# A change to a kernel

A Trainium2 kernel in Tile for eight cores. Each change is traced through the code before it is run; then its result is given, and at the end why.

## The inputs

From the reference program:

~~~python
D_MODEL = 1024
BATCH = 1
SEQ = 512
DEPTH = 1
HEAD_DIM = 64
NORM_EPS = 1e-6
RWKV_HEADS = 8
RWKV_WIDTH = RWKV_HEADS * HEAD_DIM
LORA_DECAY = 64
LORA_AAA = 64
LORA_GATE = 128
RWKV_COLS = 3 * RWKV_WIDTH + LORA_DECAY + LORA_AAA + LORA_GATE
RWKV_SPLITS = (RWKV_WIDTH, 2 * RWKV_WIDTH, 3 * RWKV_WIDTH,
               3 * RWKV_WIDTH + LORA_DECAY, 3 * RWKV_WIDTH + LORA_DECAY + LORA_AAA)
RWKV_GN_EPS = 64e-5
CONV_WIDTH = 512
CONV_K = 3
CONV_COLS = 3 * CONV_WIDTH
ATTN_GROUPS = ((128, 1), (512, 4), (2048, 16))
HEADS_PER_GROUP = 4
ATTN_HEADS = HEADS_PER_GROUP * len(ATTN_GROUPS)
ATTN_WIDTH = ATTN_HEADS * HEAD_DIM
ATTN_COLS = 3 * ATTN_WIDTH
ATTN_OUT_WIDTH = HEADS_PER_GROUP * HEAD_DIM
ALIBI_MAX_EXP = 8.0
N_BRANCH = 3
GATE_COLS = N_BRANCH * D_MODEL
IN_COLS = RWKV_COLS + CONV_COLS + ATTN_COLS + GATE_COLS
IN_SPLITS = (RWKV_COLS, RWKV_COLS + CONV_COLS, RWKV_COLS + CONV_COLS + ATTN_COLS)
D_FF = ((8 * D_MODEL + 767) // 768) * 256
~~~

The reference program's inputs, by name, type and shape, before any split over the cores:

~~~text
x: bfloat16 [1, 512, 1024]
norm_mix_pre: bfloat16 [1, 1024]
norm_mix_post: bfloat16 [1, 1024]
norm_ffn_pre: bfloat16 [1, 1024]
norm_ffn_post: bfloat16 [1, 1024]
w_in: bfloat16 [1, 1024, 8704]
rwkv_mu: bfloat16 [1, 1792]
rwkv_w0: bfloat16 [1, 512]
rwkv_w_up: bfloat16 [1, 64, 512]
rwkv_a0: bfloat16 [1, 512]
rwkv_a_up: bfloat16 [1, 64, 512]
rwkv_g_up: bfloat16 [1, 128, 512]
rwkv_k_k: bfloat16 [1, 512]
rwkv_k_a: bfloat16 [1, 512]
rwkv_r_k: bfloat16 [1, 8, 64]
rwkv_ln_w: bfloat16 [1, 512]
rwkv_ln_b: bfloat16 [1, 512]
conv_w: bfloat16 [1, 3, 512]
w_branch: bfloat16 [1, 1280, 1024]
w_out: bfloat16 [1, 1024, 1024]
w_ffn_in: bfloat16 [1, 1024, 5632]
w_ffn_out: bfloat16 [1, 2816, 1024]
~~~

## The kernel

This version passes the check below. Parts that the changes do not touch are left out, as marked.

~~~python
import math
import ml_dtypes
import numpy as np
import concourse.bass as bass
from concourse import mybir
from concourse.replica_groups import get_cc_xor_peer_info
BF = mybir.dt.bfloat16
F32 = mybir.dt.float32
ACT = mybir.ActivationFunctionType
OP = mybir.AluOpType
AX = mybir.AxisListType
GROUPS = [list(range(8))]
OFF_CONV, OFF_ATT, OFF_GATE = 1792, 3328, 5632
PAD = 16
def input_shard_spec():
    ax = ("core_a", "core_b", "hbm")
    return {
        "x": (None, ax, None),
        "rwkv_w0": (None, ax),
        "rwkv_a0": (None, ax),
# ... lines 21 to 31 left out
def _tables():
# ... lines 33 to 36 left out
    for lv in range(7):
        b = 1 << lv
        m = (r // (2 * b) == c // (2 * b)) & (r % (2 * b) >= b) & (c % (2 * b) < b)
        mats.append(m.T if lv else m)
# ... lines 41 to 55 left out
    for pid in range(8):
# ... lines 57 to 59 left out
        for g in range(3):
# ... lines 61 to 65 left out
            if g == 0:
                ki, kp = (np.arange(512) // 4) * 4.0, np.arange(512) % 4
                ko = 768
            else:
                ki, kp = qi, qp
# ... lines 71 to 77 left out
            aug[pid, 3:6, ko:ko + n] = kp
# ... lines 79 to 81 left out
def kernel(tc, ins, outs):
    nc = tc.nc
    x, w_in, out = ins["x"], ins["w_in"], outs[0]
# ... lines 85 to 89 left out
    G, SP = nc.gpsimd, nc.sync
    vp = nc.vector.partition_id()
    jv = nc.vector.snap((vp % 2) * 2)
    NOSYNC = mybir.DependencyInfo(mybir.DependencyClass.NoSync, mybir.DependencyReason.DATA)
    class InOrder:
        def __init__(self, eng):
            self.eng, self.last = eng, None
        def __getattr__(self, name):
            f = getattr(self.eng, name)
            def call(*a, **kw):
                i = f(*a, **kw)
                if self.last is not None:
                    tc.add_manual_dep(i.ins, self.last.ins.name, NOSYNC, reason="issue order")
# ... lines 103 to 105 left out
    V, S, T = InOrder(nc.vector), InOrder(nc.scalar), InOrder(nc.tensor)
# ... lines 107 to 112 left out
    ):
        cur = [sb]
        def mk(shape, dt, name, **kw):
            return cur[0].tile(shape, dt, name=name, **kw)
        def mkp(shape, dt, name, **kw):
            return sb.tile(shape, dt, name=name, **kw)
        def bank(tag, shape=(128, 512), dt=F32, name="pt"):
            return ps.tile(list(shape), dt, name=name, tag=tag, bufs={"A": 4, "B": 2, "C": 2}[tag])
        mm, tr = T.matmul, T.transpose
        pending, extra, owed, held = [], [], [0], set()
# ... lines 123 to 128 left out
        def fill(n, ev=1):
            owed[0] = min(owed[0], 0) + n
            fresh = set()
            while owed[0] > 0:
                for lst, k in ((pending, 0), (extra, 0), (extra, 1)):
                    if len(lst) > k and lst[k] not in fresh and (ev > 0 or lst[k] not in held):
                        break
                else:
                    short.append((int(owed[0]), len(pending), len(extra)))
                    return
                g = lst[k]
                if g in held:
                    held.discard(g)
                    ev -= 1
                n = advance(lst, k)
                if n is None:
                    held.add(g)
                    fresh.add(g)
                elif n is True:
                    fresh.add(g)
                else:
                    owed[0] -= n
        short = []
        def require(g):
            while g in extra:
                held.discard(extra[0])
                advance(extra)
        def need(g):
            for lst in (pending, extra):
# ... lines 158 to 169 left out
        SP.dma_start(out=x_own[:], in_=x[0])
# ... lines 171 to 173 left out
        for n, nm in enumerate(["norm_mix_pre", "norm_mix_post", "norm_ffn_pre", "norm_ffn_post"]):
            (SP if n % 2 else nc.scalar).dma_start(out=gn[n * 8:(n + 1) * 8, :], in_=ins[nm][0].rearrange("(k p) -> k p", p=128))
        SP.dma_start(out=w_lora[:], in_=w_in[0, :, 1536:1792].rearrange("(k p) c -> p k c", p=128))
        pid = SP.partition_id()
        hd = SP.snap(pid // 2)
        jj = SP.snap(pid % 2)
        for n in range(3):
            SP.dma_start(out=w_rkv[:, :, n], in_=w_in[0, :, bass.ds(pid * 64 + n * 512, 64)].rearrange("(k p) c -> p k c", p=128))
        mu_b = mk([128, 3, 64], BF, "mu_b")
        SP.dma_start(out=mu_b[:], in_=ins["rwkv_mu"][:, 0:1536].rearrange("o (n c) -> o n c", n=3)[:, :, bass.ds(pid * 64, 64)]
                     .to_broadcast([128, 3, 64]))
        mu_c = mk([128, 2], BF, "mu_c")
        SP.dma_start(out=mu_c[:], in_=ins["rwkv_mu"][0, 1536:1792].rearrange("(n p) -> p n", n=2))
        ident, sut, sui = cbf[:, 0], cbf[:, 1], cbf[:, 2]
        w_za = mk([128, 128], BF, "w_za")
# ... lines 189 to 197 stand in the diff
            nm = ["rwkv_k_k", "rwkv_k_a", "rwkv_r_k", "rwkv_ln_w", "rwkv_ln_b"][n]
            src = ins[nm][0] if nm == "rwkv_r_k" else ins[nm][:]
            return SP.dma_start(out=prm[:, n, :], in_=src.to_broadcast([128, 64]))
        param(0)
        param(1)
        mhalf = mkp([128, 4], F32, "mhalf")
        G.memset(mhalf[:], -0.5)
        ones_bf = mkp([128, 128], BF, "ones_bf")
        G.memset(ones_bf[:], 1.0)
        ones_f = mkp([128, 128], F32, "ones_f")
        G.memset(ones_f[:], 1.0)
        Hs = [mk([128, 4, PAD + 512], BF, f"H{n}") for n in range(2)]
        for n in range(2):
            G.memset(Hs[n][:, :, 0:PAD], 0.0)
# ... lines 212 to 214 left out
        G.memset(Z[:, :, 0:PAD], 0.0)
# ... lines 216 to 220 left out
        V.tensor_copy(out=identf[:], in_=ident[0:64, 0:64])
        tp = bank("A", (128, 8, 64), BF)
        for k in range(8):
            tr(tp[:, k], x_own[:, k * 128:(k + 1) * 128], ident[0:64, 0:64])
        gps = bank("A", (128, 32), BF)
        tr(gps[:], gn[:], ident[0:32, 0:32])
        gcol = mkp([128, 32], F32, "gcol")
        def gb(n):
            return gcol[:, n * 8:(n + 1) * 8].unsqueeze(2).to_broadcast([128, 8, 64])
        ssa = mk([64, 1], F32, "ssa")
        V.tensor_tensor(ssa[:], ss0[:, 0:1], ss0[:, 1:2], OP.add)
        ssb0 = mk([64, 1], F32, "ssb0")
        V.tensor_scalar(ssb0[:], ssa[:], 1.0 / 1024, 1e-6, OP.mult, OP.add)
        rs0 = mk([64, 1], F32, "rs0")
        G.tensor_tensor(rs0[:], ssb0[:], mhalf[0:64, 0:1], OP.pow)
        xT = mkp([128, 8, 64], BF, "xT")
        S.copy(xT[:], tp[:])
        V.tensor_copy(out=gcol[:], in_=gps[:])
        xg0 = mk([128, 8, 64], F32, "xg0")
        V.tensor_tensor(xg0[:], tp[:], gb(0), OP.mult)
        def bcast_rows(rr, name):
            dgr = mk([64, 64], F32, name + "_dg")
            V.tensor_scalar(dgr[:], identf[:], rr, None, OP.mult)
            prb = bank("B", (128, 64))
# ... lines 245 to 248 left out
        V.tensor_tensor(h_own[:], xg0[:], rb0[:].unsqueeze(1).to_broadcast([128, 8, 64]), OP.mult)
# ... lines 250 to 257 left out
        zl = bank("A", (128, 2, 64))
# ... lines 259 to 262 left out
        S.copy(z_own[:], zl[:])
# ... lines 264 to 268 left out
        tc.add_manual_dep(gather_h(1).ins, z_sent.ins.name, NOSYNC, reason="issue order")
        def warm(n):
            pw = bank("A")
            for _ in range(n):
                mm(pw[:, 0:128], lhsT=ones_bf[:], rhs=ones_bf[:], start=True, stop=True, skip_group_check=True)
        warm(14)
        gsq = mkp([128, 8, 3], BF, "gsq")
        V.tensor_copy(out=gsq[:, :, 0], in_=ones_bf[:, 0:8])
        gsf = mkp([128, 8], F32, "gsf")
        V.tensor_tensor(gsf[:], gcol[:, 8:16], gcol[:, 8:16], OP.mult)
        V.tensor_copy(out=gsq[:, :, 1], in_=gsf[:])
# ... lines 280 to 283 left out
        G.tensor_tensor(xsq[:], xT[:], xT[:], OP.mult)
        xg = mkp([128, 8, 64], F32, "xg")
        G.tensor_tensor(xg[:], xT[:], gb(2), OP.mult)
        xg1 = mkp([128, 8, 64], F32, "xg1")
        G.tensor_tensor(xg1[:], xT[:], gb(1), OP.mult)
        sA = mkp([64, 1], F32, "sA")
        halves = mkp([64, NQ], F32, "halves")
        G.memset(halves[:], 0.0)
        for q in range(NQ):
            G.memset(halves[q * TQ:(q + 1) * TQ, q:q + 1], 1.0)
        ident32 = mkp([64, 64], F32, "ident32")
        V.tensor_scalar(ident32[:], identf[:], 32.0, None, OP.mult)
        mu_f = mk([128, 2], F32, "mu_f")
        V.tensor_copy(out=mu_f[:], in_=mu_c[:])
        omu = mk([128, 2], F32, "omu")
        V.tensor_scalar(omu[:], mu_f[:], -1.0, 1.0, OP.mult, OP.add)
        wr_f = w_rkv[:].rearrange("p k n c -> p k (n c)")
        for q in range(2):
# ... lines 302 to 307 stand in the diff
            d = SP.dma_start(out=out_, in_=in_)
            tc.add_manual_dep(d.ins, seen_i.ins.name, SYNC, reason="behind the gather")
        def cols(off, n):
            return w_in[0, :, bass.ds(off, n)].rearrange("(k p) c -> p k c", p=128)
        late(cf[:], d_cf[:, 0:386])
        late(cbf[:, 4:10], d_cbf[:, 4:10])
        w_xk = mk([128, 8, 2, 64], BF, "w_xk")
        late(w_xk[:, :, 0], cols(pid * 64 + (OFF_CONV + 1024), 64))
        late(w_xk[:, :, 1], cols(hd * 64 + (OFF_ATT + 768), 64))
        for n in range(2, 5):
# ... lines 318 to 322 left out
        SP.dma_start(out=g_up[:], in_=ins["rwkv_g_up"][0])
        w_gate = mk([128, 8, 3, 128], BF, "w_gate")
        late(w_gate[:, :, 1, :], cols(pid * 128 + (OFF_GATE + 1024), 128))
        w_att = mk([128, 8, 8, 64], BF, "w_att")
        for s, (sec, g) in enumerate([(0, 0), (0, 1), (0, 2), (1, 1), (1, 2), (2, 0), (2, 1), (2, 2)]):
            late(w_att[:, :, s, :], cols(hd * 64 + (OFF_ATT + sec * 768 + g * 256), 64))
# ... lines 329 to 331 left out
        k12 = mk([76, 2, 256], BF, "kT12")
        k0 = mk([76, 512], BF, "kT0")
        for t_, lo, hi in ((q1_[64:76].rearrange("p a b -> p (a b)"), 0, 768), (k0[64:76], 768, 1280),
                           (k12[64:76].rearrange("p a b -> p (a b)"), 1280, 1792)):
            late(t_, d_aug[bass.ds(pid, 1), :, lo:hi].rearrange("o p f -> (o p) f"))
        cvw_b = mk([64, 3], BF, "cvw_b")
        SP.dma_start(out=cvw_b[:], in_=ins["conv_w"][0].rearrange("n c -> c n"))
# ... lines 339 to 345 left out
        w_br = mkp([128, 10, 1024], BF, "w_br")
        late(w_br[:, 4:10], ins["w_branch"][0, 512:1280].rearrange("(k p) c -> p k c", p=128))
        late(w_br[:, 0:4], ins["w_branch"][0, 0:512].rearrange("(k p) c -> p k c", p=128))
        w_o = mkp([128, 8, 1024], BF, "w_o")
        late(w_o[:], ins["w_out"][0].rearrange("(k p) c -> p k c", p=128))
        def Hc(k, c, sh=0):
            return Hk(k)[:, PAD - sh + c * 128:PAD - sh + (c + 1) * 128]
        def mb(m, n=2):
            return m.unsqueeze(1).to_broadcast([128, n, 128])
        def bc(ap, n=2):
            return ap.unsqueeze(1).to_broadcast([128, n, 64])
        def bc2(ap):
            return ap.unsqueeze(2).to_broadcast([128, 2, 64])
        tts = [[mk([128, 2, 2, 128], BF, f"tt{n}_{c}") for c in range(2)] for n in range(2)]
        lts = [mk([128, 2, 128], BF, f"lt{c}") for c in range(2)]
        lms = [[mk([128, 2, 2, 128], BF, f"lm{n}_{c}") for c in range(2)] for n in range(3)]
        hsel = mk([128, 8, 2, 128], BF, "hsel")
# ... lines 363 to 369 stand in the diff
        yc_r = mk([64, 8, 32], BF, "yc_r")
        gtr = [mkp([128, 8, 64], BF, f"gtr{n}") for n in range(3)]
        def a2a(dst, src, pat, name):
            with tc.collective(replica_groups=GROUPS, shared_outs=[dst[:]], sems=1, stream=name) as cc:
                (rv,) = cc.sems
                inc = cc.remote_dma_broadcast_einops(dst[:], src[:], remote_sem=rv, rearrange=pat)
                cc.wait_inc(rv, inc, acquire=[dst[:]])
        def g_x():
            px = bank("A")
            for k in range(8):
                mm(px[:], lhsT=w_xk[:, k].rearrange("p a b -> p (a b)"), rhs=Hk(k)[:, PAD:], start=k == 0, stop=k == 7)
                yield 512
            yield None
            S.copy(k0[0:64], px[64:128])
            S.copy(xcs[:], px[0:64])
        def g_qk():
            pq = bank("A", (128, 2, 256))
            for n in range(2):
                for k in range(8):
                    mm(pq[:, n], lhsT=w_att[:, k, 2 * n:2 * n + 2].rearrange("p a b -> p (a b)"), rhs=hs_(k),
                       start=(n == 0 and k == 0), stop=(n == 1 and k == 7))
                    yield 256
            yield None
            S.activation(q1_[0:64, 0], pq[0:64, 0], ACT.Copy, scale=0.125)
# ... lines 394 to 405 stand in the diff
                for k in range(8):
                    mm(pv[:, c], lhsT=Hc(k, c), rhs=w_att[:, k, 5], start=(c == 0 and k == 0), stop=False)
                    yield 64
            for pp in range(2):
                for k in range(8):
# ... lines 411 to 417 stand in the diff
            sl = slice(pp * 128, (pp + 1) * 128)
            sA = bank("CA"[pp])
            sB = bank("CB"[pp])
            for g in range(3):
                n = 512 if g == 0 else 128
                o = sA[:] if g == 0 else sB[:, 128 * g - 128:128 * g]
                kt = k0[:] if g == 0 else k12[:, g - 1, sl]
                mo = 0 if g == 0 else 384 + 128 * g
                mm(o, lhsT=ident, rhs=amask[:, pp, mo:mo + n], start=g < 2, stop=False)
# ... lines 427 to 429 left out
            nm = mk([128, 3], F32, f"nm{pp}")
# ... lines 431 to 433 left out
            pe = pes[pp] = mk([128, 768], BF, f"pe{pp}")
            l_ = mk([128, 2], F32, f"l{pp}")
            S.activation(pe[:, 0:512], sA[:], ACT.Exp, bias=nm[:, 2:3], accum_out=l_[:, 0:1])
            S.activation(pe[:, 512:768], sB[:, 0:256], ACT.Exp, bias=nm[:, 2:3], accum_out=l_[:, 1:2])
            rls[pp] = l_
        def g_div(pp, wait):
# ... lines 440 to 442 left out
            rl = mk([128, 2], F32, f"rl{pp}")
            V.tensor_tensor(rl[:, 0:1], rls[pp][:, 0:1], rls[pp][:, 1:2], OP.add)
            V.reciprocal(rl[:, 1:2], rl[:, 0:1])
            dgs[pp] = mk([128, 128], BF, f"dg{pp}")
            V.tensor_scalar(dgs[pp][:], ident, rl[:, 1:2], None, OP.mult)
            yield True
        yc_v = yc_s[:].rearrange("p s (w q) -> p s w q", q=2)
        ptss = [None, None]
        def g_pt(pp):
            pts = ptss[pp] = mk([128, 6, 128], BF, f"pts{pp}")
            for lo, hi in ((0, 4), (4, 6)):
                pt_ps = bank("A", (128, 4, 128))
                for n in range(lo, hi):
                    mm(pt_ps[:, n - lo], lhsT=pes[pp][:, n * 128:(n + 1) * 128], rhs=dgs[pp][:], start=n == lo, stop=n == hi - 1)
                if lo == 0:
                    S.copy(pts[:, lo:hi], pt_ps[:, 0:hi - lo])
                else:
                    V.tensor_copy(out=pts[:, lo:hi], in_=pt_ps[:, 0:hi - lo])
                yield 128 * (hi - lo)
        def g_py(pp, wait):
# ... lines 463 to 473 stand in the diff
        def g_conv():
            cvw = mk([64, 3], F32, "cvw")
            V.tensor_copy(out=cvw[:], in_=cvw_b[:])
            u = mk([64, 514], F32, "u")
            G.memset(u[:, 0:2], 0.0)
            require(gx)
            p1 = bank("A")
            for k in range(8):
                mm(p1[:], lhsT=w_conv[:, k].rearrange("p a b -> p (a b)"), rhs=Hk(k)[:, PAD:], start=k == 0, stop=k == 7)
# ... lines 483 to 485 left out
            S.copy(bsb[:], p1[64:128])
# ... lines 487 to 492 left out
            G.tensor_tensor(v1[:], v1[:], v2[:], OP.add)
# ... lines 494 to 496 left out
            G.tensor_tensor(v1[:], v1[:], v3[:], OP.add)
            G.tensor_tensor(yb_s[:], v1[:].rearrange("p (s t) -> p s t", s=8),
                            bsb[:].rearrange("p (s t) -> p s t", s=8), OP.mult)
            a2a(yb_r, yb_s, "R p S t -> S p R t", "yb")
        def g_gate(n):
            pg = bank("A")
# ... lines 503 to 509 left out
            G.tensor_scalar(gts[:], tgt[:].rearrange("p (s t) -> p s t", s=8), 0.5, 0.5, OP.mult, OP.add)
            a2a(gtr[n], gts, "R p S t -> S p R t", f"gate{n}")
        def g_sq():
            pA = bank("A", (64, 1))
            for k in range(8):
                mm(pA[:], lhsT=xsq[:, k], rhs=ones_bf[:, 0:1], start=k == 0, stop=k == 7)
            yield 256
            yield None
            V.tensor_scalar(sA[:], pA[:], 1024e-6, None, OP.add)
# ... lines 519 to 522 left out
        lmx = [mk([128, 512], F32, f"lmix{n}") for n in range(2)]
        def shift_mix(n, rows_, dst):
            V.scalar_tensor_tensor(dst, Z[rows_, n, PAD - 1:PAD + 511], mu_f[rows_, n:n + 1], lmx[n][rows_], OP.mult, OP.add)
        late_gate = []
        gsb = mk([128, 4, 64], F32, "gsb")
        def g_g():
            gtm = bank("A", (128, 4, 64))
            for c in range(4):
                mm(gtm[:, c], lhsT=late_gate[0][:, c * 128:(c + 1) * 128], rhs=g_up[:], start=c == 0, stop=c == 3)
            yield 256
            yield None
            S.copy(gsb[:], gtm[:])
        rkvs = mk([128, 4, 192], F32, "rkvs")
        kk0 = mk([128, 4, 64], F32, "kk0")
        kksq = mk([128, 4, 64], F32, "kksq")
        kks = mk([128, 4], F32, "kks")
        kksm = mk([128, 4], F32, "kksm")
# ... lines 540 to 550 stand in the diff
                hf, c2 = c // 2, c % 2
                if prs[hf] is None:
                    prs[hf] = bank("B", (128, 2, 256))
                pr = prs[hf]
                for k in ks:
                    mm(pr[:, c2, 0:192], lhsT=Hc(k, c), rhs=wr_f[:, k], start=(c2 == 0 and k == 0), stop=False)
                    yield 192
                    mm(pr[:, c2, 0:192], lhsT=Hc(k, c, 1), rhs=w2[:, k], start=False, stop=(c2 == 1 and k == 7))
                    yield 192
        def kk_norm(hf):
            h2s = slice(hf * 2, hf * 2 + 2)
            pr = prs[hf]
            V.tensor_tensor(kk0[:, h2s], pr[:, :, 64:128], bc(prm[:, 0]), OP.mult)
            S.activation(kksq[:, h2s], kk0[:, h2s], ACT.Square)
            V.tensor_reduce(kks[:, h2s], kksq[:, h2s], AX.X, OP.add)
            V.tensor_scalar(kksm[:, h2s], kks[:, h2s], 1e-12, None, OP.max)
            G.tensor_tensor(kinv[:, h2s], kksm[:, h2s], mhalf[:, 0:2], OP.pow)
        def kk_scale(hf):
# ... lines 569 to 576 stand in the diff
        lwa = mk([128, 512], BF, "lwa")
        lx0 = mk([64, 512], F32, "lx0")
        shift_mix(0, slice(0, 64), lx0[:])
        S.activation(lwa[0:64], lx0[:], ACT.Tanh)
        shift_mix(0, slice(64, 128), lwa[64:128])
        for pp in range(2):
            for n in range(2):
                V.tensor_copy(out=hsel[:, n * 4:n * 4 + 4, pp], in_=Hs[n][:, :, bass.ds(jv + (PAD + pp), 128, step=4)])
        owed[0] = 0
# ... lines 586 to 592 stand in the diff
        S.activation(tz[:], za_ps[:], ACT.Tanh, scale=0.5)
        lw = mk([128, 4, 64], F32R, "lw")
        cdec = -0.5 * math.exp(-0.5)
        V.tensor_scalar(lw[:], tz[:, :, 0:64], 1.0, cdec, OP.add, OP.mult)
        need(rk[2])
        kk_norm(0)
        a_ = mk([128, 4, 64], F32, "a_")
        V.tensor_scalar(a_[:], tz[:, :, 64:128], 0.5, 0.5, OP.mult, OP.add)
        cum = bank("A", (128, 2, 4, 64))
        mm(cum[:, 1], lhsT=cf[:, 128:256].bitcast(F32R), rhs=lw[:], start=True, stop=False)
        mm(cum[:, 0], lhsT=cf[:, 0:128].bitcast(F32R), rhs=lw[:], start=False, stop=True)
        eie = mk([128, 2, 4, 64], F32, "eie")
        eni = mk([128, 4, 64], F32, "eni")
        S.activation(eie[:, 1], cum[:, 1], ACT.Exp)
        S.activation(eni[:], cum[:, 0], ACT.Exp, scale=-1.0)
        kka = mk([128, 4, 64], F32, "kka")
        V.tensor_tensor(kka[:], a_[:], eni[:], OP.mult)
        kk_scale(0)
        S.activation(lmx[1][:], Z[:, 1, PAD:], ACT.Copy, scale=omu[:, 1:2])
        lx1 = lmx[0]
        S.activation(lx1[:], Z[:, 1, PAD - 1:PAD + 511], ACT.Copy, scale=mu_f[:, 1:2])
        need(rk[3])
        zcs, plts = [None, None], [None, None]
        def z_mul(lv, hf):
            zs = mk([128, 2, 128], BF, f"zs{lv}_{hf}", tag=f"zs{hf}", bufs=2)
            V.tensor_tensor(zs[:], zcs[hf][:], mb(cbf[:, 3]), OP.mult)
# ... lines 619 to 629 stand in the diff
                c = hf * 2 + c2
                mm(zcs[hf][:, c2], lhsT=cm[:, 0, c], rhs=cm[:, 1, c], start=c2 == 0, stop=c2 == 1)
            plts[hf] = bank("A", (128, 2, 128))
            for c2 in range(2):
# ... lines 634 to 639 stand in the diff
        kan = mk([128, 4, 64], F32, "kan")
        G.tensor_scalar(kan[:], a_[:], -1.0, None, OP.add)
        G.tensor_tensor(kan[:], kan[:], bc(prm[:, 1], 4), OP.mult)
        def g_kr():
# ... lines 644 to 651 stand in the diff
            V.tensor_scalar(vmean[:], vsum[:], 1.0 / 64, None, OP.mult)
# ... lines 653 to 666 stand in the diff
            for n, (li, ri, msk) in enumerate([(2, 0, sut), (1, 3, sui), (2, 3, sui)]):
                pm = bank("A", (128, 4, 128))
                for c in range(4):
                    mm(pm[:, c], lhsT=cm[:, li, c], rhs=cm[:, ri, c], start=c == 0, stop=c == 3)
                    yield 128
                yield None
                V.tensor_tensor(mpq[:, n], pm[:], mb(msk, 4), OP.mult)
        def g_mv():
            yield True
            pmv = bank("A", (128, 4, 64))
            for c in range(4):
# ... lines 678 to 684 stand in the diff
        mixed = [mkp([128, 8, 64], F32, f"mixed{n}") for n in range(2)]
        mix01 = mkp([128, 8, 64], BF, "mix01")
        mix2 = mkp([128, 8, 64], BF, "mix2")
        pos = []
# ... lines 689 to 699 stand in the diff
                pos.extend(bank("B", (128, 4, 64)) for _ in range(2))
            order = [(m, k) for m in range(8) for k in range(8)] if last else [(m, k) for k in range(8) for m in range(8)]
            for m, k in order:
                mm(pos[m // 4][:, m % 4], lhsT=w_o[:, k, m * 128:(m + 1) * 128], rhs=src[:, k],
                   start=(first and m % 4 == 0 and k == 0), stop=(last and m % 4 == 3 and k == 7))
                yield 64
        def g_mix():
            for _ in range(3):
                yield True
            require(gates[0])
            pb1 = bank("A", (128, 8, 64))
            yield from g_branch(pb1, 4, 8)
# ... lines 712 to 738 stand in the diff
            for c2 in range(2):
                tcur = tts[(lv + 1) % 2][hf][:, c2]
                mm(zc[:, c2], lhsT=lms[(lv - 1) // 2][hf][:, (lv - 1) % 2, c2], rhs=tcur[:, 0], start=c2 == 0, stop=c2 == 1)
            zz[hf] = mk([128, 2, 128], BF, f"zs{lv}_{hf}", tag=f"zs{hf}", bufs=2)
            if hf == 0:
                S.copy(zz[hf][:], zc[:])
            else:
                V.tensor_copy(out=zz[hf][:], in_=zc[:])
        def u_step(hf, lv):
            dst = tts[lv % 2]
            for c2 in range(2):
                told = tts[(lv + 1) % 2][hf][:, c2, 1] if lv else ident
                if lv < 6:
                    mm(tps[hf][:, c2, 0], lhsT=told, rhs=zz[hf][:, c2], start=False, stop=False, skip_group_check=True)
                mm(tps[hf][:, c2, 1], lhsT=zz[hf][:, c2], rhs=told, start=False, stop=c2 == 1, skip_group_check=True)
            lo = 0 if lv < 6 else 1
            if hf == 0:
                S.copy(dst[hf][:, :, lo:2], tps[hf][:, :, lo:2])
            else:
                V.tensor_copy(out=dst[hf][:, :, lo:2], in_=tps[hf][:, :, lo:2])
        def t_init(hf):
            tps[hf] = bank("B", (128, 2, 2, 128))
            mm(tps[hf][:].rearrange("p c n s -> p (c n) s"), lhsT=ident, rhs=ident.unsqueeze(1).to_broadcast([128, 4, 128]),
               start=True, stop=False, skip_group_check=True)
        gram_l(0)
        zz[0] = z_mul(0, 0)
        levels(0)
        fill(1600, 0)
        t_init(0)
        kk_scale(1)
        u_step(0, 0)
        fill(3500)
        z_step(0, 1)
        fill(500)
# ... lines 773 to 782 stand in the diff
        for c in range(4):
            mm(dps[:, c], lhsT=lw[:, c].bitcast(F32), rhs=cf[:, 384:386], start=c == 0, stop=c == 3)
        dd = mk([64, 4, 2], F32, "dd")
        S.activation(dd[:], dps[:], ACT.Exp)
        V.tensor_tensor(fsc[:], dd[:, 0:3, 0], dd[:, 1:4, 1], OP.mult)
        sgl = mk([128, 512], BF, "sgl")
        for i in range(5):
            z_step(0, i + 2)
            if i == 1:
                S.activation(lmx[1][:], lx1[:], ACT.Tanh, scale=0.5)
                G.tensor_scalar(sgl[:], lmx[1][:], 0.5, 0.5, OP.mult, OP.add)
                late_gate.append(sgl)
                pending.append(w_g)
            u_step(1, i)
            fill(1100, 1)
            u_step(0, i + 2)
# ... lines 799 to 815 stand in the diff
        ypss = [None] * 2
# ... lines 817 to 841 stand in the diff
                mm(yps[:, c2], lhsT=mpq[:, 2, hf * 2 + c2], rhs=v_tm[:, hf * 2 + c2], start=c2 == 0, stop=False)
            for c2 in range(2):
                mm(yps[:, c2], lhsT=mpq[:, 1, hf * 2 + c2], rhs=wu[:, hf * 2 + c2, 64:128], start=False, stop=False)
        def y_outer(c, stop):
            mm(ypss[c // 2][:, c % 2], lhsT=ft[:, c - 1], rhs=st[:, c - 1], start=False, stop=stop)
        def y_norm(hf):
            h2s = slice(hf * 2, hf * 2 + 2)
            S.activation(ysq[:, h2s], ypss[hf][:], ACT.Square)
            V.tensor_reduce(yvar[:, h2s], ysq[:, h2s], AX.X, OP.add)
            V.tensor_scalar(yvt[:, h2s], yvar[:, h2s], 1.0 / 64, 64e-5, OP.mult, OP.add)
            V.tensor_tensor(yl[:, h2s], ypss[hf][:], lng[:, h2s], OP.mult)
            G.tensor_tensor(yrs[:, h2s], yvt[:, h2s], mhalf[:, 0:2], OP.pow)
        def y_out(hf):
            h2s = slice(hf * 2, hf * 2 + 2)
# ... lines 856 to 865 stand in the diff
        b2 = mk([128, 4, 64], F32, "b2", tag="bb", bufs=2)
        G.tensor_tensor(b2[:], b1[:], kp[:], OP.mult)
        bs = mk([128, 4], F32, "bs")
        V.tensor_reduce(bs[:], b2[:], AX.X, OP.add)
        b3 = mk([128, 4, 64], F32, "b3", tag="bb", bufs=2)
        G.tensor_tensor(b3[:], rkvs[:, :, 128:192], bs[:].unsqueeze(2).to_broadcast([128, 4, 64]), OP.mult)
        b4 = mk([128, 4, 64], F32, "b4", tag="bb", bufs=2)
        G.tensor_tensor(b4[:], b3[:], bc(prm[:, 4], 4), OP.add)
        solve(0)
        u_step(1, 5)
        need(w_g)
        G.tensor_tensor(bong[:], b4[:], gsb[:], OP.mult)
        G.tensor_tensor(lng[:], gsb[:], bc(prm[:, 3], 4), OP.mult)
        fill(1000, 2)
        z_step(1, 6)
        state(0)
        fill(500, 0)
        carry(1, [1])
        fill(600, 1)
# ... lines 885 to 887 left out
        fill(900, 1)
        solve(1)
        y_outer(1, True)
        fill(900, 0)
# ... lines 892 to 894 left out
        fill(900, 0)
# ... lines 896 to 898 left out
        fill(900, 0)
        y_outer(3, True)
        y_t(0)
        fill(700, 0)
        y_norm(1)
        require(conv)
        pending += [g_score(0), g_score(1), g_div(0, 3), g_pt(0), g_div(1, 0), g_pt(1), g_py(0, 1), g_py(1, 0)]
        fill(1400, 2)
        y_out(1)
        fill(1400, 2)
        fill(1200, 2)
        y_t(1)
        ya_r = mk([64, 8, 64], BF, "ya_r")
        a2a(ya_r, ya_s, "R p S t -> S p R t", "ya")
        to_yt(yt[:, 4:8], yb_r)
        extra.append(g_mix())
        while pending or extra:
            fill(1200, 3)
        print("SHORT", short)
        for b in range(2):
            for j in range(2):
                src = yc_r[:].rearrange("p (h b j) (w q) -> p h b j w q", b=2, j=2, q=2)
                dst = yt[b * 64:(b + 1) * 64, 8:10].rearrange("p h (w j q) -> p h w j q", j=2, q=2)
                V.tensor_copy(out=dst[:, :, :, j], in_=src[:, :, b, j])
        pb2 = bank("A", (128, 8, 64))
# ... lines 924 to 926 left out
        for _ in g_branch(pb2, 8, 10):
            pass
        V.tensor_tensor(mix2[:], pb2[:], gtr[2][:], OP.mult)
# ... lines 930 to 948 left out
        for n in range(2):
            SP.dma_start(out=w_f1[:, :, n * 352:(n + 1) * 352],
                         in_=ins["w_ffn_in"][0, :, bass.ds(pid * 352 + n * 2816, 352)].rearrange("(k p) c -> p k c", p=128))
        w_f2 = mk([128, 3, 1024], BF, "w_f2")
        SP.dma_start(out=w_f2[:, 0:2], in_=ins["w_ffn_out"][0, 0:256, :].rearrange("(k p) c -> p k c", p=128))
        SP.dma_start(out=w_f2[0:96, 2], in_=ins["w_ffn_out"][0, 256:352, :])
# ... lines 955 to 967 left out
        def tb(ap):
            return ap.unsqueeze(1).to_broadcast([128, 8, ap.shape[1]])
        pS = bank("A", (64, 3))
        pB = bank("A", (64, 1))
# ... lines 972 to 976 left out
        V.tensor_scalar(s1[:], pS[:, 0:1], 1.0 / 1024, 1e-6, OP.mult, OP.add)
        r1 = small("r1")
        G.tensor_tensor(r1[:], s1[:], mhalf[0:64, 0:1], OP.pow)
        colsum(pB, xog, gsq[:, :, 0:1], range(4, 8))
        sC = small("sC")
        V.tensor_reduce(sC[:], pS[:, 1:3], AX.X, OP.add)
# ... lines 983 to 985 left out
        for n in range(2):
            ks = slice(n * 4, n * 4 + 4)
            V.tensor_tensor(ogg[:, ks], pos[n][:], g12[:, ks].unsqueeze(2).to_broadcast([128, 4, 64]), OP.mult)
# ... lines 989 to 991 left out
        V.scalar_tensor_tensor(u1[:], sC[:], r1[:], sB[:], OP.mult, OP.add)
        u2 = small("u2")
        V.scalar_tensor_tensor(u2[:], u1[:], r1[:], sA[:], OP.mult, OP.add)
        r2 = small("r2")
        G.tensor_tensor(r2[:], u2[:], mhalf[0:64, 0:1], OP.pow)
# ... lines 997 to 1000 left out
        def pre(q):
            V.tensor_tensor(hh[q][:], ogg[:, :, tqs(q)], tb(rb1[:, tqs(q)]), OP.mult)
            V.tensor_tensor(hh2[q][:], hh[q][:], xg[:, :, tqs(q)], OP.add)
# ... lines 1004 to 1016 left out
        for n in range(2):
            ks = slice(n * 4, n * 4 + 4)
            V.tensor_tensor(og[:, ks], pos[n][:], gcol[:, 8 + n * 4:12 + n * 4].unsqueeze(2).to_broadcast([128, 4, 64]), OP.mult)
# ... lines 1020 to 1024 left out
        V.tensor_copy(out=r1w[:], in_=pr1[:])
# ... lines 1026 to 1028 left out
        def ffn_in(q):
            for m in range(3):
                n = rows[m]
                pf = bank("A", (128, 2, 8, TQ))
# ... lines 1033 to 1039 left out
                V.scalar_tensor_tensor(sg[0:n], th[0:n], 1.0, pf[0:n, 0], OP.add, OP.mult)
                V.scalar_tensor_tensor(acts[q][0:n, m], sg[0:n], 0.5, pf[0:n, 1], OP.mult, OP.mult)
        def to_tokens(dst, src):
            for k in range(8):
                j = k // 2
                mm(dst[j * TQ:(j + 1) * TQ, k % 2], lhsT=src[:, k], rhs=ident, start=k % 2 == 0, stop=k % 2 == 1)
        def residual(q):
            pt_ = bank("C", (128, 2, 128))
            to_tokens(pt_, og[:, :, tqs(q)])
            V.scalar_tensor_tensor(x1[:, q], pt_[:].rearrange("p a b -> p (a b)"), r1w[:, q:q + 1], x_tok[:, q], OP.mult, OP.add)
        frs = [None] * NQ
        def ffn_out(q):
            fo = mk([128, 8, 8, TQ], BF, f"fo{q}")
            for mp in range(4):
# ... lines 1054 to 1060 left out
                if mp % 2 == 0:
                    S.copy(dst, pfo[:])
# ... lines 1063 to 1069 left out
        def reduce(q):
            pz = bank("A", (128, 8, TQ))
            for r in range(8):
                mm(pz[:], lhsT=ident, rhs=frs[q][:, r], start=r == 0, stop=r == 7)
# ... lines 1074 to 1076 left out
            V.tensor_tensor(fg[:], pz[:], gcol[:, 24:32].unsqueeze(2).to_broadcast([128, 8, TQ]), OP.mult)
            pN = bank("A", (TQ, 1))
            for k in range(8):
                mm(pN[:], lhsT=sq[:, k], rhs=ones_bf[:, 0:1], start=k == 0, stop=k == 7)
            s3 = mk([TQ, 1], F32, f"s3{q}")
            V.tensor_scalar(s3[:], pN[:], 1.0 / 1024, 1e-6, OP.mult, OP.add)
            r3 = mk([TQ, 1], F32, f"r3{q}")
            G.tensor_tensor(r3[:], s3[:], mhalf[0:TQ, 0:1], OP.pow)
            fts[q] = bank("B", (128, 2, 128))
# ... lines 1086 to 1088 left out
        def finish(q):
            xo = mk([128, 256], BF, f"xo{q}")
            V.scalar_tensor_tensor(xo[:], fts[q][:].rearrange("p a b -> p (a b)"), r3s[q][:], x1[:, q], OP.mult, OP.add)
            XO = XOs[q]
            with tc.collective(replica_groups=GROUPS, shared_outs=[XO[:]], sems=1, stream=f"xo{q}") as cc:
                (rv,) = cc.sems
                engines = [mybir.EngineType.Pool, mybir.EngineType.SP] + [mybir.EngineType.Activation] * q
                for arm in tc.SwitchCoreId(engines):
# ... lines 1097 to 1104 left out
                    if r == 0:
                        cc.wait_inc(rv, sum(bin(to_first(n).peer_dma_mask).count("1") for n in range(8)), acquire=[XO[:]])
                        for j in range(4):
                            dst = out[0, :, j * 256:(j + 1) * 256].rearrange("(r q t) c -> q t r c", r=8, q=NQ)[q]
                            (nc.scalar if q and j >= 2 else SP).dma_start(out=dst, in_=XO[j * TQ:(j + 1) * TQ])
# ... lines 1110 to 1121 left out
~~~

## The check

Each version is built for the chip and then run in the instruction-level simulator with its race detector on. The run must end, and the outputs must be finite and agree with the reference within bounds. A version can fail by a data race, a semaphore race, a deadlock, NaN or inf, wrong values, a read of memory that it has not written, or a refusal by the build. The simulator fills memory that was never written with NaN and refuses most reads of bytes that still belong to an earlier tile. Tile gives a tile its slot at its first write; tiles of one tag take their slots in the order in which the code first writes them, while other ready work may be reordered; a deadlock over slots is found when the kernel is built. The race detector takes semaphore waits and drains, with what follows from them, as order. Queue order serves between TensorE's matmuls and transposes, except in the row-tile case below; on another engine it does not order a compute instruction's write after an earlier compute instruction's read, whatever the distance. It also counts as data races, when nothing orders them, two engines on one PSUM bank and 32-partition quadrant, reads included; two matmuls from different row tiles of one tiling mode into one bank and quadrant; and two Pool instructions in which different Q7 cores both read or both write the same 16 partitions, the cores being counted from each operand's start partition. A wait on an engine's compute instruction covers its earlier compute instructions. Most reads of SBUF or PSUM bytes last written under another tensor's name are refused, padding included.

## Change 1, to the kernel above

~~~diff
--- before.py
+++ after.py
@@ -189,9 +189,10 @@
         G.memset(w_za[:], 0.0)
         SP.dma_start(out=w_za[0:64, 0:64], in_=ins["rwkv_w_up"][0])
         SP.dma_start(out=w_za[64:128, 64:128], in_=ins["rwkv_a_up"][0])
-        za0 = mk([1, 128], BF, "za0")
-        SP.dma_start(out=za0[:, 0:64], in_=ins["rwkv_w0"][:])
-        SP.dma_start(out=za0[:, 64:128], in_=ins["rwkv_a0"][:])
+        za0 = mk([128, 128], BF, "za0")
+        G.memset(za0[:], 0.0)
+        SP.dma_start(out=za0[0:1, 0:64], in_=ins["rwkv_w0"][:])
+        SP.dma_start(out=za0[0:1, 64:128], in_=ins["rwkv_a0"][:])
         cf = mkp([128, 386], F32, "cf")
         prm = mk([128, 5, 64], BF, "prm")
         def param(n):
@@ -302,6 +303,15 @@
             ks = slice(q * 4, q * 4 + 4)
             V.tensor_tensor(w2[:, ks], wr_f[:, ks], mu_b[:].rearrange("p n c -> p (n c)").unsqueeze(1).to_broadcast([128, 4, 192]), OP.mult)
             V.tensor_tensor(wr_f[:, ks], wr_f[:, ks], w2[:, ks], OP.subtract)
+        cm = mk([128, 4, 4, 128], BF, "cm")
+        st = mk([128, 3, 64], BF, "st")
+        gt = mk([128, 2, 128], BF, "gt")
+        ft = mk([128, 3, 128], BF, "ft")
+        ya_tm = mk([128, 5, 64], BF, "ya_tm")
+        vat = mk([128, 9, 64], BF, "vat")
+        V.memset(cm[64:128], 0.0)
+        for t_ in (st[64:128], gt[:], ft[64:128], ya_tm[:], vat[:, 8]):
+            V.memset(t_, 0.0)
         seen = mk([128, 1], BF, "seen")
         seen_i = V.tensor_copy(out=seen[:], in_=Hk(0)[:, PAD:PAD + 1])
         def late(out_, in_):
@@ -363,7 +373,6 @@
         def hs_(k):
             return hsel[:, k].rearrange("p a b -> p (a b)")
         xcs = mk([64, 512], F32, "xcs")
-        vat = mk([128, 8, 64], BF, "vat")
         yb_s = mk([64, 8, 64], BF, "yb_s")
         yc_s = mk([64, 8, 32], BF, "yc_s")
         yb_r = mk([64, 8, 64], BF, "yb_r")
@@ -394,12 +403,12 @@
             V.tensor_scalar(q1_[0:64, 1], pq[64:128, 0], 0.125, None, OP.mult)
             S.activation(q1_[0:64, 2], pq[0:64, 1], ACT.Copy, scale=0.125)
             S.copy(k12[0:64, 0], pq[64:128, 1])
-            pk = bank("A", (64, 512))
+            pk = bank("A", (128, 512))
             for k in range(8):
-                mm(pk[:, 0:256], lhsT=w_att[:, k, 4], rhs=hs_(k), start=k == 0, stop=k == 7)
+                mm(pk[:, 0:256], lhsT=w_att[:, k, 4:6].rearrange("p a b -> p (a b)"), rhs=hs_(k), start=k == 0, stop=k == 7)
                 yield 256
             yield None
-            S.copy(k12[0:64, 1], pk[:, 0:256])
+            S.copy(k12[0:64, 1], pk[0:64, 0:256])
         def g_v():
             pv = bank("A", (128, 8, 64))
             for c in range(4):
@@ -411,7 +420,7 @@
                     mm(pv[:, 4 + 2 * pp:6 + 2 * pp], lhsT=hsel[:, k, pp], rhs=w_att[:, k, 6:8], start=False, stop=(pp == 1 and k == 7))
                     yield 128
             yield None
-            S.copy(vat[:], pv[:])
+            S.copy(vat[:, 0:8], pv[:])
         pes, dgs, rls = [None, None], [None, None], [None, None]
         def g_score(pp):
             require(qk)
@@ -463,11 +472,11 @@
             for _ in range(wait):
                 yield True
             require(vs)
-            py = bank("A", (64, 128))
+            py = bank("A", (128, 128))
             for n in range(6):
                 vi = n if n < 4 else 4 + 2 * pp + (n - 4)
-                mm(py[:], lhsT=vat[:, vi], rhs=ptss[pp][:, n], start=n == 0, stop=n == 5)
-            V.tensor_copy(out=yc_v[:, :, :, pp], in_=py[:].rearrange("p (s w) -> p s w", s=8))
+                mm(py[:], lhsT=vat[:, vi:vi + 2].rearrange("p a b -> p (a b)"), rhs=ptss[pp][:, n], start=n == 0, stop=n == 5)
+            V.tensor_copy(out=yc_v[:, :, :, pp], in_=py[0:64].rearrange("p (s w) -> p s w", s=8))
             if pp == 1:
                 a2a(yc_r, yc_s, "R p S t -> S p R t", "yc")
             yield 768
@@ -540,11 +549,10 @@
         kinv = mk([128, 4], F32, "kinv")
         kp = mk([128, 4, 64], F32, "kp")
         kkn = mk([128, 4, 64], F32, "kkn")
-        a_tm = mk([128, 4, 128], BF, "a_tm")
-        bkr = mk([128, 3, 4, 64], BF, "bkr")
+        aab = mk([128, 4, 192], BF, "aab")
+        kr_ = mk([128, 4, 128], BF, "kr_")
         v_tm = mk([128, 4, 64], BF, "v_tm")
         vsum = mk([128, 4], F32, "vsum")
-        cm = mk([64, 4, 4, 128], BF, "cm")
         prs = [None, None]
         def g_rkv(cs, ks):
             for c in cs:
@@ -569,8 +577,8 @@
             h2s = slice(hf * 2, hf * 2 + 2)
             S.copy(rkvs[:, h2s], prs[hf][:, :, 0:192])
             V.tensor_tensor(kkn[:, h2s], kk0[:, h2s], bc2(kinv[:, h2s]), OP.mult)
-            V.scalar_tensor_tensor(a_tm[:, h2s, 0:64], kkn[:, h2s], -1.0, eie[:, 1, h2s], OP.mult, OP.mult)
-            V.tensor_tensor(bkr[:, 0, h2s], kka[:, h2s], kkn[:, h2s], OP.mult)
+            V.scalar_tensor_tensor(aab[:, h2s, 64:128], kkn[:, h2s], -1.0, eie[:, 1, h2s], OP.mult, OP.mult)
+            V.tensor_tensor(aab[:, h2s, 0:64], kka[:, h2s], kkn[:, h2s], OP.mult)
         rk = [g_rkv(range(4), range(4))] + [g_rkv([c], range(4, 8)) for c in range(4)]
         pending += rk
         S.activation(lmx[0][:], Z[:, 0, PAD:], ACT.Copy, scale=omu[:, 0:1])
@@ -586,7 +594,7 @@
         fill(3000)
         za_ps = bank("A", (128, 4, 128))
         for c in range(4):
-            mm(za_ps[:, c], lhsT=ones_bf[0:1, :], rhs=za0[:], start=c == 0, stop=False)
+            mm(za_ps[:, c], lhsT=ones_bf[:], rhs=za0[:], start=c == 0, stop=False)
         for c in range(4):
             mm(za_ps[:, c], lhsT=lwa[:, c * 128:(c + 1) * 128], rhs=w_za[:], start=False, stop=c == 3)
         tz = mk([128, 4, 128], F32, "tz", tag="tgt", bufs=2)
@@ -619,11 +627,11 @@
             return zs
         def gram_t(hf):
             h2s = slice(hf * 2, hf * 2 + 2)
-            pab = bank("A", (64, 2, 2, 128), BF)
+            pab = bank("A", (128, 2, 128), BF)
             for c2 in range(2):
-                tr(pab[:, 0, c2], a_tm[:, hf * 2 + c2, 0:64], ident)
-                tr(pab[:, 1, c2], bkr[:, 0, hf * 2 + c2], ident)
-            V.tensor_copy(out=cm[:, 0:2, h2s], in_=pab[:])
+                tr(pab[:, c2], aab[:, hf * 2 + c2, 0:128], ident)
+            V.tensor_copy(out=cm[0:64, 1, h2s], in_=pab[0:64])
+            V.tensor_copy(out=cm[0:64, 0, h2s], in_=pab[64:128])
         def gram_l(hf):
             zcs[hf] = bank("C", (128, 2, 128))
             for c2 in range(2):
@@ -634,6 +642,9 @@
                 c = hf * 2 + c2
                 mm(plts[hf][:, c2], lhsT=cm[:, 1, c], rhs=cm[:, 0, c], start=c2 == 0, stop=c2 == 1)
         need(rk[4])
+        gx = g_x()
+        extra.append(gx)
+        fill(1500, 0)
         gram_t(0)
         kk_norm(1)
         S.activation(eie[:, 0], cum[:, 0], ACT.Exp)
@@ -644,8 +655,8 @@
             yield True
             G.tensor_scalar(kan[:], kan[:], 1.0, None, OP.add)
             G.tensor_tensor(kp[:], kan[:], rkvs[:, :, 64:128], OP.mult)
-            G.tensor_tensor(bkr[:, 1], kp[:], eni[:], OP.mult)
-            G.tensor_tensor(bkr[:, 2], rkvs[:, :, 0:64], eie[:, 0], OP.mult)
+            G.tensor_tensor(kr_[:, :, 0:64], kp[:], eni[:], OP.mult)
+            G.tensor_tensor(kr_[:, :, 64:128], rkvs[:, :, 0:64], eie[:, 0], OP.mult)
             yield None
             V.tensor_reduce(vsum[:], rkvs[:, :, 128:192], AX.X, OP.add)
             vmean = mk([128, 4], F32, "vmean")
@@ -653,14 +664,13 @@
             G.tensor_tensor(v_tm[:], rkvs[:, :, 128:192], vmean[:].unsqueeze(2).to_broadcast([128, 4, 64]), OP.subtract)
             for _ in range(4):
                 yield True
-            pkr = bank("A", (64, 2, 4, 128), BF)
+            pkr = bank("A", (128, 4, 128), BF)
             for c in range(4):
-                tr(pkr[:, 0, c], bkr[:, 1, c], ident)
-                tr(pkr[:, 1, c], bkr[:, 2, c], ident)
-                yield 256
-            yield None
-            S.copy(cm[:, 2], pkr[:, 0])
-            V.tensor_copy(out=cm[:, 3], in_=pkr[:, 1])
+                tr(pkr[:, c], kr_[:, c], ident)
+                yield 128
+            yield None
+            V.tensor_copy(out=cm[0:64, 2], in_=pkr[0:64])
+            V.tensor_copy(out=cm[0:64, 3], in_=pkr[64:128])
             yield True
         mpq = mk([128, 3, 4, 128], BF, "mpq")
         def g_mpq():
@@ -678,7 +688,7 @@
                 mm(pmv[:, c], lhsT=mpq[:, 0, c], rhs=v_tm[:, c], start=c == 0, stop=c == 3)
             yield 256
             yield None
-            S.copy(a_tm[:, :, 64:128], pmv[:])
+            S.copy(aab[:, :, 128:192], pmv[:])
         w_g, w_mv = g_g(), g_mv()
         gates = [g_gate(n) for n in range(3)]
         yt = mkp([128, 10, 64], BF, "yt")
@@ -689,11 +699,11 @@
         def to_yt(dst, src):
             for b in range(2):
                 V.tensor_copy(out=dst[b * 64:(b + 1) * 64], in_=src[:, b::2])
-        def g_branch(pbk, k0_, k1_):
-            for m in range(8):
+        def g_branch(pbk, k0_, k1_, m0=0, m1=8):
+            for m in range(m0, m1):
                 for k in range(k0_, k1_):
-                    mm(pbk[:, m], lhsT=w_br[:, k, m * 128:(m + 1) * 128], rhs=yt[:, k],
-                       start=(m == 0 and k == k0_), stop=(m == 7 and k == k1_ - 1))
+                    mm(pbk[:, m - m0], lhsT=w_br[:, k, m * 128:(m + 1) * 128], rhs=yt[:, k],
+                       start=(m == m0 and k == k0_), stop=(m == m1 - 1 and k == k1_ - 1))
                     yield 64
         def g_project(src, first, last):
             if first:
@@ -712,27 +722,29 @@
             to_yt(yt[:, 0:4], ya_r)
             yield None
             V.tensor_tensor(mixed[1][:], pb1[:], gtr[1][:], OP.mult)
-            pb0 = bank("A", (128, 8, 64))
-            yield from g_branch(pb0, 0, 4)
-            yield None
             for q in range(2):
                 ms = slice(q * 4, q * 4 + 4)
-                V.tensor_tensor(mixed[0][:, ms], pb0[:, ms], gtr[0][:, ms], OP.mult)
+                pb0 = bank("A", (128, 4, 64))
+                yield from g_branch(pb0, 0, 4, q * 4, q * 4 + 4)
+                yield None
+                V.tensor_tensor(mixed[0][:, ms], pb0[:], gtr[0][:, ms], OP.mult)
                 V.tensor_tensor(mix01[:, ms], mixed[0][:, ms], mixed[1][:, ms], OP.add)
         kr, mpqs = g_kr(), g_mpq()
         pending += [kr, mpqs, w_mv]
-        gx, qk, vs = g_x(), g_qk(), g_v()
+        qk, vs = g_qk(), g_v()
         conv = g_conv()
-        extra += [gx, conv, qk, gates[1], gates[0], vs, g_sq(), gates[2]]
+        extra += [conv, qk, gates[1], gates[0], vs, g_sq(), gates[2]]
         owed[0] = 0
+        fill(1000, 0)
         tps = [None] * 2
         zz = [None] * 2
+        masked = [None]
         def levels(hf):
             V.tensor_tensor(lms[0][hf][:], plts[hf][:].unsqueeze(1).to_broadcast([128, 2, 2, 128]),
                             cbf[:, 4:6].unsqueeze(2).to_broadcast([128, 2, 2, 128]), OP.mult)
             S.copy(lts[hf][:], plts[hf][:])
             for n in range(1, 3):
-                G.tensor_tensor(lms[n][hf][:], lts[hf][:].unsqueeze(1).to_broadcast([128, 2, 2, 128]),
+                masked[0] = G.tensor_tensor(lms[n][hf][:], lts[hf][:].unsqueeze(1).to_broadcast([128, 2, 2, 128]),
                                 cbf[:, 4 + 2 * n:6 + 2 * n].unsqueeze(2).to_broadcast([128, 2, 2, 128]), OP.mult)
         def z_step(hf, lv):
             zc = bank("C", (128, 2, 128))
@@ -773,10 +785,11 @@
         gram_t(1)
         u_step(0, 1)
         fill(900, 0)
-        G.tensor_tensor(lx1[:], lx1[:], lmx[1][:], OP.add)
         gram_l(1)
         zz[1] = z_mul(0, 1)
         levels(1)
+        lx_i = G.tensor_tensor(lx1[:], lx1[:], lmx[1][:], OP.add)
+        tc.add_manual_dep(lx_i.ins, masked[0].ins.name, NOSYNC, reason="issue order")
         t_init(1)
         fsc = mk([64, 3], F32, "fsc")
         dps = bank("A", (64, 4, 2))
@@ -799,17 +812,13 @@
             z_step(1, i + 1)
             fill(1100, 1)
         tfin = tts[0]
-        st = mk([64, 3, 64], BF, "st")
         wu = mk([128, 4, 128], BF, "wu")
-        gt = mk([64, 2, 64], BF, "gt")
-        ft = mk([64, 3, 128], BF, "ft")
         ysq = mk([128, 4, 64], F32, "ysq")
         yvar = mk([128, 4], F32, "yvar")
         yvt = mk([128, 4], F32, "yvt")
         yl = mk([128, 4, 64], F32, "yl")
         yrs = mk([128, 4], F32, "yrs")
         yn = mk([128, 4, 64], F32, "yn")
-        ya_tm = mk([128, 4, 64], BF, "ya_tm")
         ya_s = mk([64, 8, 64], BF, "ya_s")
         bong = mk([128, 4, 64], F32, "bong")
         lng = mk([128, 4, 64], F32, "lng")
@@ -817,25 +826,25 @@
         def solve(hf):
             xps = bank("B", (128, 2, 128))
             for c2 in range(2):
-                mm(xps[:, c2], lhsT=tfin[hf][:, c2, 1], rhs=a_tm[:, hf * 2 + c2], start=c2 == 0, stop=c2 == 1)
+                mm(xps[:, c2], lhsT=tfin[hf][:, c2, 1], rhs=aab[:, hf * 2 + c2, 64:192], start=c2 == 0, stop=c2 == 1)
             V.tensor_copy(out=wu[:, hf * 2:hf * 2 + 2], in_=xps[:])
         def state(c):
-            hp = bank("B", (64, 64))
-            mm(hp[:], lhsT=bkr[:, 1, c], rhs=v_tm[:, c], start=True, stop=False)
-            mm(hp[:], lhsT=bkr[:, 0, c], rhs=wu[:, c, 64:128], start=False, stop=c == 0)
+            hp = bank("B", (128, 64))
+            mm(hp[:], lhsT=kr_[:, c], rhs=v_tm[:, c], start=True, stop=False)
+            mm(hp[:], lhsT=aab[:, c, 0:128], rhs=wu[:, c, 64:128], start=False, stop=c == 0)
             if c:
                 mm(hp[:], lhsT=gt[:, c - 1], rhs=st[:, c - 1], start=False, stop=True)
-            V.tensor_scalar(st[:, c], hp[:], fsc[:, c:c + 1], None, OP.mult)
+            V.tensor_scalar(st[0:64, c], hp[0:64], fsc[:, c:c + 1], None, OP.mult)
         def carry(cg, cfs):
-            g_ps = bank("A", (64, 64))
-            mm(g_ps[:], lhsT=ident[0:64, 0:64], rhs=ident[0:64, 0:64], start=True, stop=False)
-            mm(g_ps[:], lhsT=wu[:, cg, 0:64], rhs=bkr[:, 0, cg], start=False, stop=True)
-            S.copy(gt[:, cg - 1], g_ps[:])
-            f_ps = bank("A", (64, len(cfs), 128))
+            g_ps = bank("A", (128, 64))
+            mm(g_ps[:], lhsT=ident, rhs=ident[:, 0:64], start=True, stop=False)
+            mm(g_ps[:], lhsT=wu[:, cg], rhs=aab[:, cg, 0:64], start=False, stop=True)
+            S.copy(gt[0:64, cg - 1, 0:64], g_ps[0:64])
+            f_ps = bank("A", (128, len(cfs), 128))
             for n, c in enumerate(cfs):
-                mm(f_ps[:, n], lhsT=ident[0:64, 0:64], rhs=cm[:, 3, c], start=n == 0, stop=False)
-                mm(f_ps[:, n], lhsT=wu[:, c, 0:64], rhs=mpq[:, 1, c], start=False, stop=n == len(cfs) - 1)
-            S.copy(ft[:, cfs[0] - 1:cfs[-1]], f_ps[:])
+                mm(f_ps[:, n], lhsT=ident, rhs=cm[:, 3, c], start=n == 0, stop=False)
+                mm(f_ps[:, n], lhsT=wu[:, c], rhs=mpq[:, 1, c], start=False, stop=n == len(cfs) - 1)
+            S.copy(ft[0:64, cfs[0] - 1:cfs[-1]], f_ps[0:64])
         def y_inner(hf):
             yps = ypss[hf] = bank("A", (128, 2, 64))
             for c2 in range(2):
@@ -856,10 +865,11 @@
             V.tensor_tensor(yn[:, h2s], yl[:, h2s], bc2(yrs[:, h2s]), OP.mult)
             V.tensor_tensor(ya_tm[:, h2s], yn[:, h2s], bong[:, h2s], OP.add)
         def y_t(hf):
-            pya = bank("B", (64, 256), BF)
+            pya = bank("B", (128, 256), BF)
             for c2 in range(2):
-                tr(pya[:, c2 * 128:(c2 + 1) * 128], ya_tm[:, hf * 2 + c2], ident)
-            V.tensor_copy(out=ya_s[:, hf * 4:hf * 4 + 4], in_=pya[:].rearrange("p (s t) -> p s t", s=4))
+                c = hf * 2 + c2
+                tr(pya[:, c2 * 128:(c2 + 1) * 128], ya_tm[:, c:c + 2].rearrange("p c d -> p (c d)"), ident)
+            V.tensor_copy(out=ya_s[:, hf * 4:hf * 4 + 4], in_=pya[0:64].rearrange("p (s t) -> p s t", s=4))
         need(w_mv)
         b1 = mk([128, 4, 64], F32, "b1", tag="bb", bufs=2)
         G.tensor_tensor(b1[:], rkvs[:, :, 0:64], bc(prm[:, 2], 4), OP.mult)
~~~

### Trace

1. The diff, in order.
 - `za0`: [1,128] becomes [128,128], with a Pool memset and two DMAs into row 0.
 - `cm` (now 128 partitions), `st`, `gt` (now [128,2,128]), `ft`, `ya_tm` (5 blocks) and `vat` (9 blocks) are made early, with Vector memsets of the padding.
 - `g_qk`, `g_v`, `g_py`: wider stationary operands, `pk`/`py` 128 rows in tag A.
 - `a_tm`/`bkr` become `aab` [128,4,192] and `kr_` [128,4,128], with users `kk_scale`, `gram_t`, `g_kr`, `g_mv`, `solve`, `state`, `carry`.
 - `za_ps`: K goes from 1 to 128.
 - `gx` is created and queued before `gram_t(0)` with `fill(1500, 0)`, and a `fill(1000, 0)` follows the later queueing.
 - `g_branch`: `m0`, `m1`; `pb0` is split into halves.
 - `levels` records `masked[0]`; the Pool add into `lx1` moves after `levels(1)`.
 - `y_t`: 128-column transposes, `pya` 128 rows.

2. `za0`. The new product is `ones_bf[:]` transposed times `za0[:]`, a sum over 128 rows. Rows 1 to 127 come from `G.memset(za0[:], 0.0)` and row 0 from the DMAs, whose write-after-write order Tile tracks. Every output row is therefore w0|a0, as before.

3. `cm` padding. `V.memset(cm[64:128], 0.0)` covers the upper half for all four sections. `gram_l` and `g_mpq` contract `cm[:, li, c]` with `cm[:, ri, c]` over 128 rows, and the upper 64 rows add 0·0. The value is unchanged.

4. `gram_t`. Is a swapped with b? `aab` columns 0:64 hold `kka*kkn` (b) and 64:128 hold a. The transpose of columns 0:128 puts b on rows 0:64 and a on rows 64:128. `cm[0:64, 1, h2s]` takes `pab[0:64]` and `cm[0:64, 0, h2s]` takes `pab[64:128]`, which matches the old sections 0 = a, 1 = b. `pab` is 2·128·2 = 512 bytes, and the Vector engine may read PSUM in any dtype by the Trainium skill's PSUM page. This holds.

5. `g_kr` transposes. `kr_` holds k then r; rows 0:64 go to section 2 and rows 64:128 to section 3, as before. `solve` uses `aab[:, c, 64:192]` = a|mv, the old `a_tm[:, c]`. These match.

6. `state`, `carry` and `y_outer`. Rows 64:128 of `hp` are finite extras that no line reads. `gt` is zero outside [0:64, 0:64], and `st` and `ft` are zero on rows 64:128, so the longer contractions add nothing. `ident` times `ident[:, 0:64]` gives the identity on rows 0:64. `fsc[:, c:c+1]` has 64 rows, like `hp[0:64]`. Closed.

7. `g_py` and `y_t`. The largest `vi` is 4+2+1 = 7, so `vat[:, 7:9]` ends in the zeroed block 8. In `y_t(0)`, c = 1 reads `ya_tm[:, 1:3]`; block 2 has no data yet but was zeroed by `V.memset(t_, 0.0)`. The later write by `y_out(1)` is a tracked write after read. For c = 3, `ya_tm[:, 3:5]` ends in zeroed block 4. Only rows 0:64 are copied.

8. `pk` takes `w_att[:, k, 4:6]`. All eight slots are loaded by the `late` loop, and `pk[0:64]` is slot 4's product. Closed. Space: `gt` +256, `ya_tm` +128 and `vat` +128 bytes; the rest keeps its bytes per partition. Growth is 512 bytes, too small to sum.

9. Tag A with `gx` open early. After `fill(1500, 0)` about three of eight matmuls of `px` are issued, so `px` keeps one of four slots. `cum` is freed by `S.activation(eie[:, 0], ...)` and `pab` by its two Vector copies, both written before `plts[0]`. A slot is then free for `plts[0]`, so no cycle shows here.

10. The generators under the added `fill(1000, 0)`. Does the extra fill change how far `g_kr` has run at later points? After `need(rk[4])` the rk generators are finished, so `pending += [kr, mpqs, w_mv]` puts `kr` first. The first statement of `g_kr` is a single `yield True`: `def g_kr():` stands at old line 643 and the hunk begins at line 644 with that yield. `advance` is left out; `fill` uses its result as the yielded value.

11. `fill(1000, 0)` by hand. `owed[0]` is 0, then 1000. First trip: `pending[0]` is `kr`, neither fresh nor held; it yields True and enters `fresh`. Second trip: `extra[0]` is `gx`, 512, owed 488. Third: `gx`, 512, owed -24. The fill ends with `kr` past its only opening yield.

12. Next come `gram_l(0)`, `z_mul(0, 0)`, `levels(0)`, then `fill(1600, 0)`: owed = -24 + 1600 = 1576, and `fresh` is a new empty set. `pending[0]` is `kr`, not held, so it is picked first even with `ev` = 0. It now runs `G.tensor_scalar(kan...)` and then `G.tensor_tensor(kp[:], kan[:], rkvs[:, :, 64:128], OP.mult)`, and also `rkvs[:, :, 0:64]` into `kr_`.

13. Who has written `rkvs` by then? The only writer shown is `S.copy(rkvs[:, h2s], prs[hf][:, :, 0:192])` in `kk_scale(hf)`. `kk_scale(0)` ran long before and filled blocks 0 and 1. `kk_scale(1)` stands after `fill(1600, 0)`, behind `t_init(0)`. Blocks 2 and 3 have no writer before this read. `kk_norm(1)` writes `kk0`, `kksq`, `kks`, `kksm` and `kinv`, not `rkvs`.

14. Could Tile delay the read until the copy? Tile derives dependencies from the traced order of accesses. The read is traced first, so the later S.copy becomes a write after read and waits for the Pool multiply. The read therefore precedes the write on every schedule.

15. Check against the version before. There, `fill(1600, 0)` was the first fill after `kr` was queued, so it consumed the `yield True`. The body ran in `fill(3500)`, after `kk_scale(1)`. That one yield was the only guard, and the added fill spends it.

16. Remaining places. `g_branch` with m0 = 4 writes `pbk[:, 0..3]`, starts at m == 4 and stops at m == 7, which fits the (128,4,64) bank. The moved `lx1` add still precedes its Tanh at i == 1. The NoSync edge runs from the `masked[0]` multiply to a later instruction on the same Pool queue, so it makes no cycle.

17. Weighing. The operand widening is consistent. The added `fill(1000, 0)` advances `g_kr` one phase too early, so Pool reads blocks 2 and 3 of `rkvs` unwritten. Those bytes are NaN fill or an earlier tile's. NaN in `kp` and `kr_` would be the consequence; the read itself comes first. The forecast is a read of memory that was never written.

Verdict before the run: it reads memory that it has not written, or goes out of bounds (chance of passing: 5 in 100).

### Result

The version read memory that it had not written, or went out of bounds.

~~~text
concourse.bass_interp.WorkerFailure: Worker process crashed during simulation: 1 (exit code 1), 2 (exit code 1), 3 (exit code 1), 4 (exit code 1), 5 (exit code 1), 6 (exit code 1), 7 (exit code 1), 8 (exit code 1)
Worker 1 raised RuntimeError: Attempt to read data for sbuf tensor rkvs_350 (id: 92) accessed memory that's partially uninitialized
(The other workers' errors are in this exception's `raised`, and on stderr.)
~~~

## Trying a fix

Steps 10 to 15 found this fault. The refused `rkvs` is "partially uninitialized": blocks 2 and 3 await `kk_scale(1)`, while the added `fill(1000, 0)` spends the opening yield of `kr`. A repair must keep that fill from advancing `kr`; queueing `pending` after it does so.

~~~diff
--- before.py
+++ after.py
@@ -731,5 +731,4 @@
                 V.tensor_tensor(mix01[:, ms], mixed[0][:, ms], mixed[1][:, ms], OP.add)
         kr, mpqs = g_kr(), g_mpq()
-        pending += [kr, mpqs, w_mv]
         qk, vs = g_qk(), g_v()
         conv = g_conv()
@@ -737,4 +736,5 @@
         owed[0] = 0
         fill(1000, 0)
+        pending += [kr, mpqs, w_mv]
         tps = [None] * 2
         zz = [None] * 2
~~~

With `pending` empty, `fill(1000, 0)` issues two more matmuls of `gx`, as before. `fill(1600, 0)` then spends the opening yield of `kr`, and its multiplies come in `fill(3500)`, behind `kk_scale(1)`. No tile grows. Each tag-A user under way is one that was there already; the `conv` bank may open in `fill(1600, 0)` once `gx` has been finished. The remaining risk is a slot deadlock or race in the widened operands that the first fault hid. Chance of passing: 84 in 100.

The patched version passed the check.

The run confirms that queueing `pending` after the added fill lets the check pass; the patched version was not run on a chip. It cures the fault and keeps the change, giving up only the advance of `kr` in `fill(1000, 0)`. The cause's "must keep that fill from advancing `kr`" is false: a second opening `yield True` would also do. "With `pending` empty" rests on the left-out `need`.

## Why change 1 failed

The deciding rule comes from the code: the order in which generators are advanced is the order in which their accesses are traced, and Tile takes its dependencies from that order. Before the change, the one opening yield of `g_kr` protected the reads, because the first fill after queueing spent it.

A chip would be harmed too (not run): stale bytes for blocks 2 and 3 would enter `kp` and `kr_`, and the later copy would not repair them.

The trace in hindsight. The forecast was right, and by the real cause. Steps 11 to 13 decided it, and their numbers recount correctly. One detail of the trace is false: step 1 lists `g_v` among the wider stationary operands, but its only change is the copy into `vat[:, 0:8]`; nothing rests on it. Step 10 rested partly on left-out lines, the bodies of `advance` and `need`; the message and the pass of the patched version agree with its reading of them. The patched version keeps the widened operands, the early `gx`, the split `pb0` and the moved `lx1` add, so the closures in steps 2 to 9 and 16 are consistent with its pass.

To carry over. When a filler call is added to a kernel that delays a generator by counting yields, recount which fill runs each phase and check that the code has by then written every part of a buffer that the phase reads.
